# A change to a kernel

A Trainium2 kernel in Tile. Each change is traced through the code before it is run; then its result is given, and at the end why.

## The inputs

From the reference program:

~~~python
D_MODEL = 1024
BATCH = 1
SEQ = 512
DEPTH = 1
D_PLE = 256
EPS = 1e-6
GLA_HEADS = 4
GLA_DK = 64
GLA_DV = 128
GLA_LOWRANK = 16
GLA_TAU = 16.0
GLA_CHUNK = 64
GLA_QK = GLA_HEADS * GLA_DK
GLA_V = GLA_HEADS * GLA_DV
CONV_WIDTH = D_MODEL // 2
CONV_K = 3
D_MIX = GLA_V + CONV_WIDTH
IN_SPLIT_SIZES = (GLA_QK, GLA_QK, GLA_V, GLA_V, GLA_LOWRANK, CONV_WIDTH, CONV_WIDTH, CONV_WIDTH)
D_IN = sum(IN_SPLIT_SIZES)
IN_SPLIT_POINTS = tuple(int(c) for c in np.cumsum(IN_SPLIT_SIZES)[:-1])
N_GROUPS = 4
EXPERTS_PER_GROUP = 4
N_EXPERTS = N_GROUPS * EXPERTS_PER_GROUP
TOP_K = 2
D_EXPERT = D_MODEL // 2
kernel_name = "hymba_gla_shortconv_hiermoe_ple"
_drawn_inputs = setup_inputs
def setup_inputs(seed: int = 0) -> dict:
    key = jax.random.key(seed)
    ks = jax.random.split(key, 24)
    f32 = jnp.float32
    def nrm(k, shape, scale):
        return jax.random.normal(k, shape, f32) * scale
    def gain(k, shape):
        return 1.0 + 0.02 * jax.random.normal(k, shape, f32)
    L = DEPTH
    return {
        "x": nrm(ks[0], (BATCH, SEQ, D_MODEL), 1.0),
        "p": nrm(ks[1], (DEPTH, BATCH, SEQ, D_PLE), 1.0),
        "g_mix": gain(ks[2], (L, D_MODEL)),
        "w_in": nrm(ks[3], (L, D_MODEL, D_IN), D_MODEL ** -0.5),
        "w_gla_gate": nrm(ks[4], (L, GLA_LOWRANK, GLA_QK), GLA_LOWRANK ** -0.5),
        "b_gla_gate": nrm(ks[5], (L, GLA_QK), 0.1),
        "g_gla_out": gain(ks[6], (L, GLA_DV)),
        "w_conv": nrm(ks[7], (L, CONV_K, CONV_WIDTH), CONV_K ** -0.5),
        "w_out": nrm(ks[8], (L, D_MIX, D_MODEL), D_MIX ** -0.5),
        "g_moe": gain(ks[9], (L, D_MODEL)),
        "w_group": nrm(ks[10], (L, D_MODEL, N_GROUPS), D_MODEL ** -0.5),
        "b_group": nrm(ks[11], (L, N_GROUPS), 0.01),
        "w_router": nrm(ks[12], (L, D_MODEL, N_EXPERTS), D_MODEL ** -0.5),
        "b_router": nrm(ks[13], (L, N_EXPERTS), 0.01),
        "w_exp_gate": nrm(ks[14], (L, N_EXPERTS, D_MODEL, D_EXPERT), D_MODEL ** -0.5),
        "w_exp_up": nrm(ks[15], (L, N_EXPERTS, D_MODEL, D_EXPERT), D_MODEL ** -0.5),
        "w_exp_down": nrm(ks[16], (L, N_EXPERTS, D_EXPERT, D_MODEL), D_EXPERT ** -0.5),
        "g_ple": gain(ks[17], (L, D_MODEL)),
        "w_ple_gate": nrm(ks[18], (L, D_MODEL, D_MODEL), D_MODEL ** -0.5),
        "w_ple_proj": nrm(ks[19], (L, D_PLE, D_MODEL), D_PLE ** -0.5),
        "g_final": gain(ks[20], (D_MODEL,)),
    }
def setup_inputs(seed=0):
    import zlib
    import numpy as np
    out = dict(_drawn_inputs(seed))
    spreads = {}
    factors = {'b_gla_gate': 2.73,
     'g_gla_out': 5.081,
     'g_moe': 3.58,
     'b_group': 4.377,
     'b_router': 8.0,
     'g_ple': 8.0,
     'g_final': 2.952}
    for name, (base, spread) in spreads.items():
        noise = np.random.default_rng([zlib.crc32(name.encode()), seed]).standard_normal(out[name].shape)
        drawn = base * np.exp(spread * noise) if base else spread * noise
        out[name] = __import__('jax').numpy.asarray(drawn.astype(out[name].dtype))
    for name, factor in factors.items():
        out[name] = (out[name] * factor).astype(out[name].dtype)
    return out
~~~

## The kernel

This version passes the check below. Parts that the changes do not touch are left out, as marked.

~~~python
from contextlib import ExitStack
import concourse.bass as bass
import concourse.tile as tile
from concourse import mybir
from concourse.masks import make_identity
from concourse._compat import with_exitstack
F32 = mybir.dt.float32
F32R = mybir.dt.float32r
BF16 = mybir.dt.bfloat16
I32 = mybir.dt.int32
U8 = mybir.dt.uint8
AF = mybir.ActivationFunctionType
OP = mybir.AluOpType
AX = mybir.AxisListType
PSUM = bass.MemoryType.PSUM
P = 128
S = 512
D = 1024
NT = S // P
NK = D // P
# ... lines 21 to 25 left out
NE = 16
# ... lines 27 to 29 left out
DPLE = 256
EPS = 1e-6
OUT_OF_RANGE = 4096.0
CAP = 96
# ... lines 34 to 44 left out
class Stream:
    def __init__(self, nc, pool, cap):
        self.nc, self.hl, self.cap, self.rest, self.held = nc, pool, cap, 0, []
        self.free, self.specs, self.loaded, self.ready, self.live = [], [], [], [], 0
# ... lines 49 to 51 left out
    def add(self, src, r0, nk, c0, cn, c1=None, c1n=0, gain=None):
        self.specs.append((src, r0, nk, c0, cn, c1, c1n, gain))
    def slot(self, cols, dt=F32):
        at = self.free.pop(0)
        return at, at[0].tile([P, cols], dt, tag=at[1], name=at[1])
    def give(self, at):
        if len(self.held) < self.rest:
            self.held.append(at)
        else:
            while len(self.held) > self.rest:
                self.free.append(self.held.pop(0))
            self.free.append(at)
        self.load()
    def load(self, n=99, parts=1, eng=None):
        eng = eng or self.nc.sync
        while n and self.free and self.specs:
# ... lines 68 to 72 left out
            src, r0, nk, c0, cn, c1, c1n, gain = spec
            w = cn + c1n
            at, raw = self.slot(nk * w)
            v = raw.rearrange("p (k c) -> p k c", k=nk)
            rows = src[r0:r0 + nk * P, :].rearrange("(k p) c -> p k c", p=P)
            for i in range(parts):
                ks = slice(nk // parts * i, nk // parts * (i + 1))
                eng.dma_start(v[:, ks, :cn], rows[:, ks, c0:c0 + cn])
                if c1n:
                    eng.dma_start(v[:, ks, cn:], rows[:, ks, c1:c1 + c1n])
            self.loaded += [(raw, nk // 2, w, 0, None, gain), (raw, nk // 2, w, 1, at, gain)]
    def split(self, hi=None, lo=None, eng=None, later=False):
        eng = eng or self.nc.vector
        raw, n, w, i, at, gain = self.loaded.pop(0)
# ... lines 87 to 89 left out
        rw = raw[:, n * w * i:n * w * (i + 1)]
        los = []
        if gain is None:
            self.nc.scalar.copy(hi, rw)
            los.append(lambda: eng.tensor_sub(lo, rw, hi.bitcast(F32)))
        else:
            for j in range(n):
                c_, g_ = slice(j * w, (j + 1) * w), gain[:, n * i + j:n * i + j + 1]
                self.nc.scalar.activation(hi[:, c_], rw[:, c_], AF.Copy, scale=g_)
                los.append(lambda c_=c_, g_=g_: eng.scalar_tensor_tensor(
                    lo[:, c_], rw[:, c_], g_, hi[:, c_].bitcast(F32), op0=OP.mult, op1=OP.subtract))
        self.ready.append([(hi[:, j * w:(j + 1) * w], lo[:, j * w:(j + 1) * w]) for j in range(n)])
        def rest():
            for lo_ in los:
                lo_()
            if at is not None:
                self.give(at)
# ... lines 107 to 115 left out
    def take(self):
        if not self.ready:
            assert self.live < self.cap
            self.pump()
        return self.ready.pop(0)
# ... lines 121 to 123 left out
def hymba_layer(ctx, tc, x, p, g_mix, w_in, w_gla_gate, b_gla_gate, g_gla_out, w_conv, w_out,
# ... lines 125 to 128 left out
    p, w_in, w_out = p[0, 0], w_in[0], w_out[0]
    ve, se, pe, ge, sy = nc.vector, nc.scalar, nc.tensor, nc.gpsimd, nc.sync
    ctx.enter_context(tc.manual_schedule())
    def pool(stack, name, bufs, **kw):
        return stack.enter_context(tc.tile_pool(name=name, bufs=bufs, **kw))
    consts = pool(ctx, "consts", 1)
    small = pool(ctx, "small", 4)
    ring = pool(ctx, "ring", 1)
    hlp = pool(ctx, "hlp", 6)
# ... lines 138 to 144 stand in the diff
    def aux_ps(name):
        return psa.tile([P, HALF], F32, tag="aux", name=name)
    def half(i):
        return slice(i * HALF, (i + 1) * HALF)
    def tok(t):
        return slice(t * P, (t + 1) * P)
    W = Stream(nc, hlp, 6)
    def add_columns(src, c0, c1=None, c1n=0, gain=None):
        for i in range(2):
            W.add(src, HALF * i, 4, c0, HALF, c1, c1n, gain if gain is None else gain[:, 4 * i:4 * i + 4])
    xt = [ring.tile([P, 2 * D], F32, tag=f"x{i}", name=f"xs{i}") for i in range(2)]
    def X(t):
        return xt[t // 2][:, (t % 2) * D:(t % 2 + 1) * D]
    ident = consts.tile([P, P], F32, name="ident")
    ones = consts.tile([P, P], F32, name="ones")
    neghalf = consts.tile([P, 1], F32, name="neghalf")
    epst = consts.tile([P, 1], F32, name="epst")
    gmoe = consts.tile([P, D], F32, name="gmoe")
    cst = consts.tile([P, 40], F32, name="cst")
    wr = consts.tile([P, NK, 20], F32, name="wr")
    brt = consts.tile([P, 20], F32, name="brt")
    lg = consts.tile([P, NT, 20], F32, name="lg")
    later = consts.tile([P, 5, 4, 4], U8, name="later")
    ohg = consts.tile([P, NT, NG], F32, name="ohg")
# ... lines 169 to 175 stand in the diff
    def make_routing():
        small_i = dict(allow_small_or_imprecise_dtypes=True)
        ge.iota(iota1, pattern=[[1, CAP]], base=1, channel_multiplier=0, **small_i)
        ge.iota(vals[:, :, :, 0], pattern=[[0, NT], [0, NE]], base=0, channel_multiplier=1, **small_i)
        ge.iota(vals[:, :, :, 1], pattern=[[P, NT], [0, NE]], base=-int(OUT_OF_RANGE), channel_multiplier=0, **small_i)
        ge.memset(onesb, 1.0)
        ge.affine_select(trib, onesb, pattern=[[1, P]], compare_op=OP.is_gt, fill=0.0, base=0, channel_multiplier=-1)
        ge.memset(later, 0.0)
        for j in range(4):
            ge.memset(later[:, :, j, j:], 1.0)
    def norm_rows(v, junk, name):
        s2 = small.tile([P, 2], F32, tag="s2", name="s2" + name)
        se.activation(junk[0], v[:, :HALF], AF.Square, scale=D ** -0.5, accum_out=s2[:, 0:1])
        ve.scalar_tensor_tensor(junk[1], v[:, HALF:], 1.0 / D, v[:, HALF:], op0=OP.mult, op1=OP.mult,
                                accum_out=s2[:, 1:2])
        m = small.tile([P, 1], F32, tag="ms", name="ms" + name)
        ve.scalar_tensor_tensor(m, s2[:, 0:1], EPS, s2[:, 1:2], op0=OP.add, op1=OP.add)
        r = small.tile([P, 1], F32, tag="rstd", name="rs" + name)
        ge.tensor_tensor(r, m, neghalf, op=OP.pow)
        return r
    def bcast(dst, vec, n, eng=ge):
# ... lines 197 to 200 left out
    mc = pool(mx, "mc", 1)
# ... lines 202 to 204 left out
    def t2k(name, dt=F32):
        return t2.tile([P, HALF], dt, tag="t2", name=name)
    def txk(name, dt=F32):
        return tx.tile([P, HALF], dt, tag="tx", name=name)
    hTh = hp.tile([P, NK, S], F32R, name="hTh")
    hTl = hp.tile([P, NK, S], F32R, name="hTl")
    gmix = cst[:, 0:8]
    add_columns(w_in, 512, 1536, 16, gain=gmix)
    for c0 in (0, 2064, 2576, 1024, 1552):
        add_columns(w_in, c0, gain=gmix)
    for ci in range(2):
        add_columns(w_out, HALF * ci)
    def load_x(t):
# ... lines 218 to 224 stand in the diff
        n = vec.shape[-1] // P
        eng.dma_start(rows[r0:r0 + n, :], vec[0].rearrange("(k p) -> k p", p=P))
    load_row(se, 0, g_mix)
    se.preload_act_table_set("natural_log_exp_and_others")
    W.free += [(ring, f"raw{i}") for i in range(3)]
    W.load(1, 2)
    load_x(1)
    W.load(1, 2)
    load_x(2)
    load_x(3)
    for r0, vec in ((8, b_gla_gate), (10, g_gla_out), (23, g_moe), (31, g_ple)):
        load_row(sy, r0, vec)
    sy.dma_start(rows[11:23, :], w_conv[0].rearrange("j (i p) -> (j i) p", p=P))
    sy.dma_start(wg, w_gla_gate[0])
    W.load()
    make_identity(nc, ident)
    ge.memset(neghalf, -0.5)
    ve.memset(ones, 1.0)
    ge.memset(epst, EPS)
    def small_loads():
        ge.dma_start(wr[:, :, 0:4], w_group[0].rearrange("(k p) c -> p k c", p=P))
        ge.dma_start(wr[:, :, 4:20], w_router[0].rearrange("(k p) c -> p k c", p=P))
        bcast(brt[:, 0:4], b_group[0], 4)
        bcast(brt[:, 4:20], b_router[0], 16)
        bcast(gmoe, g_moe[0], D)
    bgla, ggla, wcv = cst[:, 8:10], cst[:, 10:11], cst[:, 11:23]
    def make_cst(a, b_):
        pt = aux_ps(f"pt_rows{a}")
        pe.transpose(pt[:, :b_], rows[:b_, :], ident[:b_, :b_])
        ve.tensor_copy(cst[:, a:b_], pt[:, a:b_])
    def warm(n, pw):
        for _ in range(n):
            pe.matmul(pw[:, :P], ones, ones, start=True, stop=True)
    pw = mm_ps("pw")
    def fold_gain():
        for k in range(NK):
            ge.tensor_scalar(wr[:, k, :], wr[:, k, :], cst[:, 23 + k:24 + k], None, op0=OP.mult)
    xn, rin = {}, {}
    def norm_in(t):
        xn[t] = junk = [txk(f"xn{t}_{i}") for i in range(2)]
        rin[t] = norm_rows(X(t)[:, :], junk, f"mix{t}")
    def scale_in(t):
        junk, r = xn[t], rin[t]
        se.mul(junk[0], X(t)[:, half(0)], r)
        ve.tensor_scalar(junk[1], X(t)[:, half(1)], r, None, op0=OP.mult)
    def tr_in(t):
        for i in range(2):
            pk = aux_ps(f"pk{t}_{i}")
            for k in range(4):
                pe.transpose(pk[:, tok(k)], xn[t][i][:, tok(k)], ident)
            pv = pk.rearrange("p (k t) -> p k t", k=4)
            dh, dl = hTh[:, 4 * i:4 * i + 4, tok(t)], hTl[:, 4 * i:4 * i + 4, tok(t)]
            se.copy(dh, pv)
            ve.tensor_sub(dl, pv, dh.bitcast(F32))
    masks = {b: mc.tile([P, P // 2], U8, name=f"mask{b}") for b in (1, 2, 4, 8, 16, 32, 64)}
    cmask = txk("cmask").rearrange("p (c t) -> p c t", t=P)
    def make_masks():
        mi, mj, mxo, mgt = (txk(f"mi{i}", I32)[:, :P] for i in range(4))
        ge.iota(mi, pattern=[[0, P]], base=0, channel_multiplier=1)
        ge.iota(mj, pattern=[[1, P]], base=0, channel_multiplier=0)
        ve.tensor_tensor(mxo, mi, mj, op=OP.bitwise_xor)
        ve.tensor_tensor(mgt, mj, mi, op=OP.is_gt)
        ve.tensor_tensor(mxo, mxo, mgt, op=OP.mult)
        for b, m_ in masks.items():
            ve.tensor_scalar(m_.rearrange("p (n b) -> p n b", b=b),
                             mxo.rearrange("p (n u b) -> p n u b", u=2, b=b)[:, :, 1, :], float(b), None, op0=OP.is_ge)
        ge.memset(cmask, 1.0)
        ge.memset(cmask[:, :, 0:1], 0.0)
    vt = []
    aT = txk("aT")[:RANK, :]
    at_ = [mc.tile([P, RANK], F32, name=f"at{t}") for t in range(NT)]
    def va_mm(t, pp, ks):
        for k in ks:
            wh, wl = va[k]
            for n, (a, b_) in enumerate(((hTh, wh), (hTh, wl), (hTl, wh))):
                for i in range(2):
                    pe.matmul(pp[i][:, :264], a[:, k, tok(t)], b_[:, i * 264:(i + 1) * 264],
                              start=(k + n == 0), stop=(k == NK - 1 and n == 2))
    def va_out(t, pp):
        v_ = t2k(f"v{t}")
        ve.tensor_copy(at_[t], pp[1][:, 248:264])
        se.copy(v_[:, :264], pp[0][:, :264])
        ve.tensor_copy(v_[:, 264:], pp[1][:, :248])
# ... lines 308 to 310 left out
    pp = {}
# ... lines 312 to 353 left out
    def proj_steps(names, done):
        ws, dst = [], []
        def step(k):
# ... lines 357 to 360 left out
            wh, wl = ws[k]
# ... lines 362 to 383 left out
        se.activation(ab, pz, AF.Abs, bias=bgla[:, pr:pr + 1])
# ... lines 385 to 387 left out
        se.activation(ab, ab, AF.Exp, scale=-1.0)
        se.activation(ab, ab, AF.Ln, bias=ones[:, 0:1])
# ... lines 390 to 441 left out
    def scores(b, cc):
        R = qz[lv.index(b) % 2]
        pl = aux_ps(f"pl{b}_{cc}").rearrange("p (c h t) -> p c h t", c=2, t=64)
# ... lines 445 to 456 left out
        ge.tensor_tensor(qk[pr], qT[pr], kT[pr], op=OP.mult)
    def diag(cc):
        pd = aux_ps(f"pdg{cc}")
# ... lines 460 to 467 left out
        se.activation(e, cum[pr], AF.Exp, scale=1.0 / TAU)
# ... lines 469 to 472 left out
        se.activation(kdv, kdv, AF.Exp, scale=1.0 / TAU)
        kE.append(kdv)
    def state_mul(pr):
        e = qE[pr]
        El.append(mc.tile([P, NT], F32, name=f"el{pr}"))
# ... lines 478 to 488 left out
    to, po_ = [], {}
# ... lines 490 to 505 left out
    def state(c):
        pd = aux_ps(f"pd{c}")
# ... lines 508 to 523 left out
        se.activation(osq[c], pm, AF.Ln, scale=1.0 / DV, bias=epst)
        se.activation(osq[c], osq[c], AF.Exp, scale=-0.5)
    def o_out(c):
        ve.scalar_tensor_tensor(to[c], to[c], ggla, osq[c], op0=OP.mult, op1=OP.mult)
    gla = [lambda: (diag_mul(0), diag_mul(1), lev_sub(1)), lambda: (lev_sub(2), lev_exp(1)),
           lambda: (diag(0), lev_sub(4), lev_exp(2), lev_mul(1)), lambda: diag(1)]
    for j, b in enumerate(lv):
        def first(j=j, b=b):
# ... lines 532 to 552 left out
    def u_out(i, pj):
        cus.append(mw.tile([P, S + 2], F32, tag="cu", name=f"cu{i}", bufs=4))
        ge.memset(cus[i][:, 0:2], 0.0)
        ve.tensor_mul(cus[i][:, 2:], pj, cT[i])
    def conv(i):
        cu, w_ = cus[i], [wcv[:, j * 4 + i:j * 4 + i + 1] for j in range(3)]
        ve.tensor_scalar(cT[i], cu[:, 2:], w_[2], None, op0=OP.mult)
        ve.scalar_tensor_tensor(cT[i], cu[:, 1:S + 1], w_[1], cT[i], op0=OP.mult, op1=OP.add)
        ve.scalar_tensor_tensor(cT[i], cu[:, 0:S], w_[0], cT[i], op0=OP.mult, op1=OP.add)
    y01, yc23 = {}, {}
    def y_tiles():
        y01["c"] = ring.tile([P, 2 * D], F32R, tag="raw3", name="yc01")
        y01["g"] = ring.tile([P, 2 * D], F32R, tag="raw4", name="yg01")
        for n in "hl":
            yc23[n] = [t2k(f"yc23{n}{i}", F32R) for i in range(2)]
    def conv_dst(i, n):
        return (y01["c"][:, (n == "l") * D + 256 * i:(n == "l") * D + 256 * (i + 1)],
                yc23[n][i // 2][:, 256 * (i % 2):256 * (i % 2 + 1)])
    def b_lo(i):
        for j in range(2):
            hi, lo = conv_dst(i, "h")[j], conv_dst(i, "l")[j]
            ve.tensor_sub(lo, cT[i][:, 256 * j:256 * (j + 1)], hi.bitcast(F32))
            for t in range(2):
                yTh[4 + i, 2 * j + t], yTl[4 + i, 2 * j + t] = hi[:, tok(t)], lo[:, tok(t)]
# ... lines 577 to 584 left out
    sgs = []
    def g_out(i, pj):
        sgs.append(t2k(f"sg{i}"))
        se.activation(sgs[i], pj, AF.Silu)
    def gla_out(t):
        for i in range(4):
            tv = to[t][:, tok(2 * (i % 2) + i // 2)]
            ge.tensor_tensor(tv, tv, sgs[i][:, tok(t)], op=OP.mult)
    def gla_split(t):
        if t < 2:
            yh, yl = (y01["g"][:, (2 * t + n) * HALF:(2 * t + n + 1) * HALF] for n in range(2))
        else:
            yh, yl = (t2k(f"yg{t}{n}", F32R) for n in "hl")
        se.copy(yh, to[t])
        ve.tensor_sub(yl, to[t], yh.bitcast(F32))
        for i in range(4):
            j = 2 * (i % 2) + i // 2
            yTh[i, t], yTl[i, t] = yh[:, tok(j)], yl[:, tok(j)]
# ... lines 603 to 605 left out
    W.add(w_ple_proj[0], 0, 2, 0, D)
    add_columns(w_exp_gate[0, 0], 0)
    for e in range(NE):
# ... lines 609 to 611 left out
        if e + 1 < NE:
            add_columns(w_exp_gate[0, e + 1], 0)
        for ci in range(2):
            W.add(w_exp_down[0, e], 0, 4, HALF * ci, HALF)
    sy.dma_start(xd[S:], x[:P])
# ... lines 617 to 624 left out
    pin, pTt, pT, wp, prj_, prjs = [], [], [], [], {}, []
    hilo = []
    def keep(tiles, dt):
        tiles.append(W.slot(2 * D, dt))
    def read_p():
        at, pi = W.slot(NT * DPLE)
        pi = pi.rearrange("p (t c) -> p t c", t=NT)
        sy.dma_start(pi, p.rearrange("(t p) c -> p t c", p=P))
        pin.extend((at, pi))
    def p_tr(k):
        pv = pTt[0][1].rearrange("p (k t) -> p k t", k=4)
        pt = aux_ps(f"ppt{k}")
        for t in range(NT):
            pe.transpose(pt[:, tok(t)], pin[1][:, t, tok(k)], ident)
        hh, hl = pv[:, k], pv[:, 2 + k]
        se.copy(hh, pt)
        ve.tensor_sub(hl, pt, hh.bitcast(F32))
        pT.append((hh, hl))
# ... lines 643 to 659 stand in the diff
        t, ci = divmod(i, 2)
        prj_[t, ci] = prjs[t // 2][1][:, half(2 * (t % 2) + ci)]
        se.copy(prj_[t, ci], pps_[i])
    prj.close()
    ringb = pool(ctx, "ringb", 1, side="right", reuse_waits="tile")
    for i in range(2):
        for t in range(NT):
            sy.dma_start(X(t)[:, half(i)], x[tok(t), half(i)])
# ... lines 668 to 670 left out
    def out_proj(t, ci, at=()):
        at = dict(at)
        pp = mm_ps(f"wo{t}_{ci}")
        for k in range(NK):
            if k in at:
                at[k]()
            if t == 0 and k % 2 == 0:
                wo.extend(W.take())
            wh, wl = wo[8 * ci + k]
            for n, (a, b_) in enumerate(((yTh, wh), (yTh, wl), (yTl, wh))):
# ... lines 681 to 687 stand in the diff
            pe.transpose(pt[:, tok(k)], X(t)[:, i * HALF + k * P:i * HALF + (k + 1) * P], ident)
# ... lines 689 to 709 stand in the diff
            plog[t] = mm_ps(f"plog{t}")
        pl = plog[t]
# ... lines 712 to 718 stand in the diff
        gt = rtp.tile([P, 5, 4, 4], F32, tag="gt", name=f"gt{t}")
        geq = rtp.tile([P, 5, 4, 4], F32, tag="geq", name=f"geq{t}")
        ve.tensor_tensor(gt, one, two, op=OP.is_gt)
        ve.tensor_tensor(geq, one, two, op=OP.is_ge)
        ve.copy_predicated(gt, later, geq)
        won = rtp.tile([P, 5, 4], F32, tag="won", name=f"won{t}")
        ve.tensor_reduce(won, gt, axis=AX.X, op=OP.add)
        og = ohg[:, t, :]
        ve.tensor_scalar(og, won[:, 0, :], 3.5, None, op0=OP.is_gt)
        ogb = og[:, :, None].to_broadcast([P, NG, EPG])
        ve.scalar_tensor_tensor(Aa[:, t], won[:, 1:5, :], 2.5, ogb, op0=OP.is_gt, op1=OP.mult)
        ve.scalar_tensor_tensor(Af[:, t], won[:, 1:5, :], 3.5, ogb, op0=OP.is_gt, op1=OP.mult)
    def rank(t):
        pr_ = mm_ps(f"prank{t}")
        av = Aa.rearrange("p t g e -> p t (g e)")
        for u in range(t + 1):
            pe.matmul(pr_[:, :NE], trib if u == t else onesb, av[:, u], start=(u == 0), stop=(u == t))
        ve.scalar_tensor_tensor(key[:, t], pr_[:, :NE], 1.0, av[:, t], op0=OP.add, op1=OP.mult)
        for e in range(2):
            ve.tensor_scalar(oh01[e][:, t, :], iota1, key[:, t, e:e + 1], None, op0=OP.is_equal)
# ... lines 739 to 748 stand in the diff
        if c0 == 0:
            sv = small.tile([CAP, 1], F32, tag="sv", name="sv" + name)
            ve.tensor_reduce(sv, pi[:CAP, 0:2], axis=AX.X, op=OP.add)
            if fill:
                ve.tensor_scalar(toki[:, e:e + 1], sv, OUT_OF_RANGE, S - 1.0, op0=OP.add, op1=OP.min)
# ... lines 754 to 761 stand in the diff
        cmax = rtp.tile([P, 1], F32, name="cmax", bufs=1)
        ve.tensor_reduce(cmax, pcnt[:, :NE], axis=AX.X, op=OP.max)
        ve.tensor_copy(cmaxi, cmax)
    wt = []
    sec = rtp.tile([P, NT, NE], BF16, name="sec", bufs=1)
    def weights():
        gl, el = lg[:, :, 0:4], lg[:, :, 4:20]
        gm = rtp.tile([P, NT], F32, name="gm", bufs=1)
        ve.tensor_reduce(gm, gl, axis=AX.X, op=OP.max)
        d_ = rtp.tile([P, NT, 4], F32, name="d_", bufs=1)
        ve.tensor_tensor(d_, gl, gm[:, :, None].to_broadcast([P, NT, 4]), op=OP.subtract)
        se.activation(d_, d_, AF.Exp)
        m = [rtp.tile([P, NT], F32, name=f"m{i}", bufs=1) for i in range(2)]
        wt.extend((d_, m))
        wt.append(rtp.tile([P, 5, 4, 4], F32, tag="gt", name="c_").rearrange("p a b c -> p (a b c)")[:, :NT * NE].rearrange("p (t e) -> p t e", t=NT))
        s_ = rtp.tile([P, 5, 4, 4], F32, tag="geq", name="s_").rearrange("p a b c -> p (a b c)")[:, :NT * NE].rearrange("p (t e) -> p t e", t=NT)
        wt.append(s_)
        for m_, a_ in zip(m, (Af.rearrange("p t g e -> p t (g e)"), sec)):
            ve.tensor_tensor(s_, el, a_, op=OP.mult)
# ... lines 781 to 786 stand in the diff
        ve.tensor_reduce(z_, d_, axis=AX.X, op=OP.add)
        ve.scalar_tensor_tensor(z_, m[1], 1.0, z_, op0=OP.add, op1=OP.mult)
        ve.reciprocal(cw[0], z_)
        ve.tensor_mul(cw[1], cw[0], m[1])
        for d2, a_, c2 in ((c_, Af.rearrange("p t g e -> p t (g e)"), cw[0]), (s_, sec, cw[1])):
            ve.tensor_tensor(d2, a_, c2[:, :, None].to_broadcast([P, NT, NE]), op=OP.mult)
        ve.tensor_tensor(c_, c_, s_, op=OP.add)
        for j in range(2, 5):
            ve.tensor_copy(vals[:, :, :, j], c_)
            if j < 4:
                ve.tensor_tensor(c_, c_, vals[:, :, :, j], op=OP.subtract)
    pps = [mm_ps(f"wo{t}_0") for t in range(NT)]
    for k in range(NK):
        if k % 2 == 0:
            wo.extend(W.take())
        wh, wl = wo[k]
        for t in range(NT):
            for n, (a, b_) in enumerate(((yTh, wh), (yTh, wl), (yTl, wh))):
                pe.matmul(pps[t], a[k, t], b_, start=(k + n == 0), stop=(k == NK - 1 and n == 2))
        if k % 2:
            W.done()
            W.pump()
    for t in range(NT):
# ... lines 810 to 820 stand in the diff
        if t == NT - 1:
            at[7] = lambda: logits(t, range(4))
        out_proj(t, 1, at)
        if t == 3:
            for u in range(2):
                sy.dma_start(xd[tok(u)], X(u))
        if t == 1:
            W.give((ring, "raw3"))
            W.give((ring, "raw4"))
        W.pump()
# ... lines 831 to 856 stand in the diff
    fullest()
    lo2 = W.split(later=True)
    lo1()
    mx.close()
    mo = pool(ctx, "mo", 1, reuse_waits="tile")
    rt = pool(ctx, "rt", 1, reuse_waits="tile")
    moe = ctx.enter_context(ExitStack())
    ohp = pool(moe, "ohp", 2, reuse_waits="tile")
    w2 = pool(moe, "w2", 3, reuse_waits="tile")
    xe = [mo.tile([P, D], F32, name=f"xe{i}") for i in range(2)]
    ye = [mo.tile([P, D], F32, name=f"ye{i}") for i in range(2)]
    def w2k(name, dt=F32):
        return w2.tile([P, HALF], dt, tag="w2", name=name)
    def one_hot(e, key, name, eng=ve):
        oh = ohp.tile([P, NT, CAP], BF16, tag="oh", name="oh" + name)
        for t in range(NT):
# ... lines 873 to 879 stand in the diff
        return t_[:, e:e + 1]
    def split_T(pt, name, n):
        hh, hl = (w2.tile([P, HALF if n > CAP else 4 * CAP], F32R, tag="xT", name=name + c_, bufs=10) for c_ in "hl")
        se.copy(hh[:, :4 * n], pt[:, :4 * n])
        ve.tensor_sub(hl[:, :4 * n], pt[:, :4 * n], hh[:, :4 * n].bitcast(F32))
        return [(hh[:, k * n:(k + 1) * n], hl[:, k * n:(k + 1) * n]) for k in range(4)]
    def transposed(src, name, n=CAP):
        pt = aux_ps("pt_" + name)
# ... lines 888 to 909 stand in the diff
            xh, xl = xT[k]
            for n, (a, b_) in enumerate(((xh, wh), (xh, wl), (xl, wh))):
                pe.matmul(dst, a, b_, start=(k + n == 0), stop=(k == nk - 1 and n == 2))
    def stream_mm(dst, xT, nk, then=(), ahead=True):
        then = dict(then)
        for h in range(nk // 2):
            mm3(dst, xT, W.take(), 2 * h, nk)
            W.done()
            if h in then:
                then[h]()
            if ahead:
                W.pump()
    def scatter(y_, idx):
        ge.indirect_dma_start(out=xd, out_offset=bass.IndirectOffsetOnAxis(ap=idx, axis=0), in_=y_, in_offset=None,
                              bounds_check=S + P - 1, oob_is_err=True, compute_op=OP.add)
    done = {0, 1}
# ... lines 926 to 932 stand in the diff
    def slots_oh(e):
        if e < NE and e not in oh:
            oh[e] = one_hot(e, key, f"{e}")
# ... lines 936 to 947 stand in the diff
        many = nc.values_load(cmaxi[0:1, 0:1], min_val=0, max_val=S)
        with tc.If(many > CAP, preferred_fallthrough_block=False):
# ... lines 950 to 956 stand in the diff
                    for k in range(xT.shape[-1] // CAP):
                        wk = wks[k % len(wks)]
                        sy.dma_start(wk, rows_[k * P:(k + 1) * P, c0:c0 + HALF])
                        pe.matmul(dst, xT[:, k * CAP:(k + 1) * CAP], wk, start=(k == 0),
                                  stop=(k == xT.shape[-1] // CAP - 1))
                def turned(dst, src):
                    pt = aux_ps("pt_v")
                    for k in range(4):
                        pe.transpose(pt[:, k * CAP:(k + 1) * CAP], src[:, tok(k)], ident[:CAP, :CAP])
# ... lines 966 to 977 stand in the diff
                        turned(xv[:, 4 * CAP * i:4 * CAP * (i + 1)], xr[:CAP, half(i)])
# ... lines 979 to 991 stand in the diff
    ohl = []
    def last_one_hot():
        ohl.append(w2.tile([P, 4 * CAP], F32, tag="xT", name="ohl", bufs=10))
        for t in range(NT):
            ve.tensor_scalar(ohl[0][:, t * CAP:(t + 1) * CAP], iota1, key[:, t, NE - 1:NE], None, op0=OP.is_equal)
    def last_one_hot_tr():
        pt = aux_ps("pt_ohl")
        for t in range(NT):
            pe.transpose(pt[:CAP, tok(t)], ohl[0][:, t * CAP:(t + 1) * CAP], ident)
        se.copy(ohT, pt[:CAP])
        a0, a1 = Af[:, :, NG - 1, EPG - 1], sec[:, :, NE - 1]
        c0 = rt.tile([P, NT], F32, name="cwl0")
        ve.tensor_mul(c0, cw[0], a0)
        ve.tensor_mul(cwl, cw[1], a1)
        ve.tensor_add(cwl, cwl, c0)
    def last_y(pd, ci):
        yh, yl = (yslot[0][1][:CAP, (2 * ci + i) * HALF:(2 * ci + i + 1) * HALF] for i in range(2))
        se.copy(yh, pd[:CAP])
        ylast.append((yh, yl))
        return lambda: ve.tensor_sub(yl, pd[:CAP], yh.bitcast(F32))
    def last_add(t, ci):
        pz = aux_ps(f"pz{t}_{ci}")
        for n, y_ in enumerate(ylast[ci]):
            pe.matmul(pz, ohT[:, tok(t)], y_, start=(n == 0), stop=(n == 1))
        x_ = X(t)[:, half(ci)]
        ve.scalar_tensor_tensor(x_, pz, cwl[:, t:t + 1], x_, op0=OP.mult, op1=OP.add)
    def read_x(t):
        if t % 2 == 0:
            xt[t // 2] = W.slot(2 * D)[1]
# ... lines 1021 to 1031 stand in the diff
        W.rest, W.cap = REST[e], CAPS[e]
        pus[e] = mm_ps(f"pu{e}")
        if e == 0:
            then = {0: lambda: (slots_mm(2), rows_of(2), slots_oh(3)), 1: lambda: x_tr(1, 0), 2: lambda: x_tr(1, 1),
                    3: lambda: (times_up(0), slots_mm(3), rows_of(3), slots_oh(4))}
        else:
            then = {3: lambda: (times_up(e), slots_oh(e + 4))}
        stream_mm(pus[e][:CAP], xTs[e], NK, then)
        pgs[e + 1] = mm_ps(f"pg{e + 1}")
        then = {1: lambda: h_tr(e), 3: lambda: silu(e + 1)}
        if e == NE - 2:
            then[3] = lambda: (silu(e + 1), se.preload_act_table_set("sigmoid_and_others"))
        stream_mm(pgs[e + 1][:CAP], xTs[e + 1], NK, then)
        for ci in range(2):
            pd = mm_ps(f"pd{e}_{ci}")
# ... lines 1047 to 1056 stand in the diff
    W.rest = 0
    W.cap = 6
    W.free += W.held
    W.held = []
    add_columns(w_ple_gate[0], 0, gain=cst[:, 31:39])
    W.specs[1:1] = [lambda: keep(yslot, F32R), lambda: read_x(0), lambda: read_x(1)]
    add_columns(w_ple_gate[0], HALF, gain=cst[:, 31:39])
    W.specs += [lambda: keep(hilo, F32R), lambda: keep(hilo, F32R), lambda: read_x(2), lambda: read_x(3)]
    W.specs.append(lambda: bcast(gmoe, g_final, D, sy))
    W.load()
    W.pump(2)
    pus[e] = mm_ps(f"pu{e}")
    stream_mm(pus[e][:CAP], xTs[e], NK, {3: lambda: times_up(e)}, ahead=False)
# ... lines 1070 to 1073 left out
    pds = [mm_ps(f"pd{e}_{ci}") for ci in range(2)]
    for ci in range(2):
        for h in range(2):
            mm3(pds[ci][:CAP], hTs[e], W.take(), 2 * h, 4)
# ... lines 1078 to 1083 left out
    def x2_tr(t, ci, later=False):
        pt = aux_ps(f"px2_{t}_{ci}")
        for k in range(4):
            pe.transpose(pt[:, tok(k)], X(t)[:, ci * HALF + k * P:ci * HALF + (k + 1) * P], ident)
        hh, hl = f2k(f"x2h{t}_{ci}", F32R), f2k(f"x2l{t}_{ci}", F32R)
        se.copy(hh, pt)
        x2T.setdefault(t, []).extend((hh[:, tok(k)], hl[:, tok(k)]) for k in range(4))
# ... lines 1091 to 1093 left out
    def norm_gate(t):
        junk = [(xe + ye)[t][:, half(i)] for i in range(2)]
        rp[t] = norm_rows(X(t)[:, :], junk, f"ple{t}")
    def gate(t, ci, at=()):
        at = dict(at)
        pg = mm_ps(f"pgate{t}_{ci}")
        for k in range(NK):
            if k in at:
                at[k]()
            mm3(pg, [None] * k + x2T[t][k:], wq[ci][k:k + 1], k, NK)
        sg = f2k(f"gate{t}_{ci}")
        se.activation(sg, pg, AF.Sigmoid, scale=rp[t])
        ve.tensor_mul(sg, sg, prj_[t, ci])
        x_ = X(t)[:, half(ci)]
        ve.tensor_add(x_, x_, sg)
    def final(t):
        j_ = (xe + ye)[t]
        r = norm_rows(X(t)[:, :], [j_[:, half(i)] for i in range(2)], f"fin{t}")
        for i in range(2):
            ve.scalar_tensor_tensor(j_[:, half(i)], X(t)[:, half(i)], r, gmoe[:, half(i)], op0=OP.mult, op1=OP.mult)
            sy.dma_start(out[tok(t), half(i)], j_[:, half(i)])
    wlo = [W.split(later=True)]
    ylo = last_y(pds[0], 0)
    wlo.append(W.split(later=True))
# ... lines 1118 to 1126 left out
    for h in range(2):
        wq[0] += W.take()
    def second():
        lo = x2_tr(0, 1, later=True)
        wlo = [W.split(later=True) for _ in range(2)]
# ... lines 1132 to 1134 left out
        for h in range(2):
            wq[0].extend(W.take())
# ... lines 1137 to 1148 left out
    for t in range(NT):
        n = t + 1
        at = [{}, {}]
# ... lines 1152 to 1165 left out
    xg, j_ = (xe + ye)[t - 1], (xe + ye)[t]
# ... lines 1167 to 1189 left out
    r = small.tile([P, 1], F32, tag="rstd", name="rs_last")
    ge.tensor_tensor(r, m, neghalf, op=OP.pow)
# ... lines 1192 to 1200 left out
def kernel(**inputs):
# ... lines 1202 to 1206 left out
    for name in _INS:
        a = _np.ascontiguousarray(inputs[name])
        arrays[f"in_{name}_dram"] = a
        args.append(nc.dram_tensor(f"in_{name}_dram", a.shape, mybir.dt.from_np(a.dtype), kind="ExternalInput").ap())
    for i, (shape, dtype) in enumerate(_OUTS):
        dt = mybir.dt.from_np(_np.dtype(dtype))
        args.append(nc.dram_tensor(f"out_{i}_dram", shape, dt, kind="ExternalOutput").ap())
# ... lines 1214 to 1217 left out
~~~

## The check

Each version is built for the chip and then run in the instruction-level simulator with its race detector on. The run must end, and the outputs must be finite and agree with the reference within bounds. A version can fail by a data race, a semaphore race, a deadlock, NaN or inf, wrong values, a read of memory that it has not written, or a refusal by the build. The simulator fills memory that was never written with NaN and refuses most reads of bytes that still belong to an earlier tile. Tile gives a tile its slot at its first write; tiles of one tag take their slots in the order in which the code first writes them, while other ready work may be reordered; a deadlock over slots is found when the kernel is built. The race detector takes semaphore waits and drains, with what follows from them, as order. Queue order serves between TensorE's matmuls and transposes, except in the row-tile case below; on another engine it does not order a compute instruction's write after an earlier compute instruction's read, whatever the distance. It also counts as data races, when nothing orders them, two engines on one PSUM bank and 32-partition quadrant, reads included; two matmuls from different row tiles of one tiling mode into one bank and quadrant; and two Pool instructions in which different Q7 cores both read or both write the same 16 partitions, the cores being counted from each operand's start partition. A wait on an engine's compute instruction covers its earlier compute instructions. Most reads of SBUF or PSUM bytes last written under another tensor's name are refused, padding included.

## Change 1, to the kernel above

~~~diff
--- before.py
+++ after.py
@@ -138,7 +138,7 @@
     ps = pool(ctx, "ps", 4, space=PSUM)
     psa = pool(ctx, "psa", 4, space=PSUM)
     dram = pool(ctx, "dram", 1, space=bass.MemoryType.DRAM)
-    h2d = dram.tile([S, D], F32, name="h2d")
+    xgd = dram.tile([S, D], F32, name="xgd")
     xd = dram.tile([S + P, D], F32, name="xd")
     def mm_ps(name):
         return ps.tile([P, HALF], F32, tag="mm", name=name)
@@ -169,7 +169,7 @@
     Aa, Af = (consts.tile([P, NT, NG, EPG], BF16, name=f"A{i}") for i in range(2))
     key = consts.tile([P, NT, NE], F32, name="key")
     iota1 = consts.tile([P, CAP], BF16, name="iota1")
-    vals = consts.tile([P, NT, NE, 5], BF16, name="vals")
+    vals = consts.tile([P, NT, NE, 8], BF16, name="vals")
     onesb = consts.tile([P, P], BF16, name="onesb")
     trib = consts.tile([P, P], BF16, name="trib")
     rtp = pool(ctx, "rtp", 2)
@@ -218,7 +218,7 @@
         for i in range(2):
             sy.dma_start(X(t)[:, half(i)], x[tok(t), half(i)])
     load_x(0)
-    rows = mc.tile([P, P], F32, name="rows")
+    rows = t2k("rows")[:, :P]
     wg = mc.tile([RANK, 256], F32, name="wg")
     ve.memset(rows, 0.0)
     def load_row(eng, r0, vec):
@@ -643,17 +643,19 @@
         if k == 1:
             W.give(pin[0])
     pps_ = {}
-    def ple(i):
+    def ple(j):
+        i, k = divmod(j, 2)
         t, ci = divmod(i, 2)
-        if i == 0:
-            for _ in range(2):
-                wp.extend(W.take())
-        pps_[i] = pp = mm_ps(f"pp{t}_{ci}")
-        for k in range(2):
-            (xh, xl), (wh, wl) = pT[k], wp[k]
-            for n, (a, b_) in enumerate(((xh, wh), (xh, wl), (xl, wh))):
-                pe.matmul(pp, a[:, tok(t)], b_[:, half(ci)], start=(k + n == 0), stop=(k == 1 and n == 2))
-        if i == 7:
+        if j < 2:
+            wp.extend(W.take())
+        if k == 0:
+            pps_[i] = mm_ps(f"pp{t}_{ci}")
+        (xh, xl), (wh, wl) = pT[k], wp[k]
+        for n, (a, b_) in enumerate(((xh, wh), (xh, wl), (xl, wh))):
+            pe.matmul(pps_[i], a[:, tok(t)], b_[:, half(ci)], start=(k + n == 0), stop=(k == 1 and n == 2))
+        if k:
+            ple_out(i)
+        if j == 15:
             W.done(2)
             W.give(pTt[0][0])
     def ple_out(i):
@@ -681,7 +683,9 @@
                 pe.matmul(pp, a[k, t], b_, start=(k + n == 0), stop=(k == NK - 1 and n == 2))
         xv = X(t)[:, half(ci)]
         ve.tensor_add(xv, xv, pp)
-    x1T, h2, s2m, rs_moe = {}, {}, {}, {}
+    x1T, xg, s2m = {}, {}, {}
+    junk = [t2k(f"junk{i}") for i in range(2)]
+    rsm = rtp.tile([P, NT], F32, name="rsm", bufs=1)
     def x1_tr(t, i):
         pt = mm_ps(f"px_{t}_{i}")
         for k in range(4):
@@ -689,21 +693,21 @@
         x1T[t, i] = mw.tile([P, HALF], F32, tag="cu", name=f"x1T{t}{i}", bufs=4)
         se.copy(x1T[t, i], pt)
     def square0(t):
-        h2[t] = h2[0] if t == 3 else [t2k(f"h2_{t}_{i}") for i in range(2)]
         s2m[t] = small.tile([P, 2], F32, tag="s2", name=f"s2moe{t}")
-        se.activation(h2[t][0], X(t)[:, half(0)], AF.Square, scale=D ** -0.5, accum_out=s2m[t][:, 0:1])
+        se.activation(junk[0], X(t)[:, half(0)], AF.Square, scale=D ** -0.5, accum_out=s2m[t][:, 0:1])
     def square1(t):
         v = X(t)[:, half(1)]
-        ve.scalar_tensor_tensor(h2[t][1], v, 1.0 / D, v, op0=OP.mult, op1=OP.mult, accum_out=s2m[t][:, 1:2])
+        ve.scalar_tensor_tensor(junk[1], v, 1.0 / D, v, op0=OP.mult, op1=OP.mult, accum_out=s2m[t][:, 1:2])
         m = small.tile([P, 1], F32, tag="ms", name=f"msmoe{t}")
         ve.scalar_tensor_tensor(m, s2m[t][:, 0:1], EPS, s2m[t][:, 1:2], op0=OP.add, op1=OP.add)
-        rs_moe[t] = small.tile([P, 1], F32, tag="rstd", name=f"rsmoe{t}")
-        ge.tensor_tensor(rs_moe[t], m, neghalf, op=OP.pow)
-    def norm_moe(t):
-        for i in range(2):
-            ve.scalar_tensor_tensor(h2[t][i], X(t)[:, half(i)], rs_moe[t], gmoe[:, half(i)],
-                                    op0=OP.mult, op1=OP.mult)
-            sy.dma_start(h2d[tok(t), half(i)], h2[t][i])
+        ge.tensor_tensor(rsm[:, t:t + 1], m, neghalf, op=OP.pow)
+    def gained(t, i):
+        if t < 2:
+            xg[t, i] = t2k(f"xg{t}_{i}")
+        else:
+            xg[t, i] = xg[t - 2, i]
+        ve.tensor_mul(xg[t, i], X(t)[:, half(i)], gmoe[:, half(i)])
+        sy.dma_start(xgd[tok(t), half(i)], xg[t, i])
     plog = {}
     def logits(t, ks=range(NK)):
         if 0 in ks:
@@ -712,7 +716,7 @@
         for k in ks:
             pe.matmul(pl[:, :20], x1T[t, k // 4][:, tok(k % 4)], wr[:, k, :], start=(k == 0), stop=(k == NK - 1))
         if NK - 1 in ks:
-            ve.scalar_tensor_tensor(lg[:, t, :], pl[:, :20], rs_moe[t], brt, op0=OP.mult, op1=OP.add)
+            ve.scalar_tensor_tensor(lg[:, t, :], pl[:, :20], rsm[:, t:t + 1], brt, op0=OP.mult, op1=OP.add)
     def route(t):
         lv_ = lg[:, t, :].rearrange("p (s j) -> p s j", j=4)
         one, two = lv_[:, :, :, None].to_broadcast([P, 5, 4, 4]), lv_[:, :, None, :].to_broadcast([P, 5, 4, 4])
@@ -739,10 +743,10 @@
     oh01 = [rtp.tile([P, NT, CAP], BF16, name=f"oh{i}", bufs=1) for i in range(2)]
     toki = rtp.tile([CAP, NE], I32, name="toki", bufs=1)
     rowi = rtp.tile([CAP, NE], I32, name="rowi", bufs=1)
-    sw = rtp.tile([CAP, NE], F32, name="sw", bufs=1)
+    sw = rtp.tile([CAP, NE, 2], F32, name="sw", bufs=1)
     pslot = rtp.tile([P, 1], F32, name="pslot", bufs=1)
     ge.iota(pslot, pattern=[[0, 1]], base=S, channel_multiplier=1, allow_small_or_imprecise_dtypes=True)
-    def slots(e, oh, vals, toki, rowi, sw, name, c0=0, c1=5, fill=False):
+    def slots(e, oh, vals, toki, rowi, sw, name, c0=0, c1=8, fill=False):
         pi = aux_ps(f"pslot{name}_{c0}")
         for t in range(NT):
             pe.matmul(pi[:CAP, c0:c1], oh[:, t, :], vals[:, t, e, c0:c1], start=(t == 0), stop=(t == NT - 1))
@@ -754,8 +758,8 @@
             else:
                 ve.tensor_scalar(toki[:, e:e + 1], sv, OUT_OF_RANGE, None, op0=OP.add)
             ve.tensor_scalar(rowi[:, e:e + 1], sv, OUT_OF_RANGE, pslot[:CAP], op0=OP.add, op1=OP.min)
-        if c1 == 5:
-            ve.tensor_reduce(sw[:, e:e + 1], pi[:CAP, 2:5], axis=AX.X, op=OP.add)
+        if c1 == 8:
+            ve.tensor_reduce(sw[:, e], pi[:CAP, 2:8].rearrange("p (w j) -> p w j", j=3), axis=AX.X, op=OP.add)
     cmaxi = rtp.tile([P, 1], I32, name="cmaxi", bufs=1)
     cw = [rtp.tile([P, NT], F32, name=f"cw{i}", bufs=1) for i in range(2)]
     def fullest():
@@ -781,6 +785,13 @@
             ve.tensor_reduce(m_, s_, axis=AX.X, op=OP.add)
         ve.tensor_sub(m[1], m[1], m[0])
         se.activation(m[1], m[1], AF.Exp)
+    def norms():
+        r3 = rtp.tile([P, NT, 3], BF16, name="r3", bufs=1)
+        for j in range(3):
+            ve.tensor_copy(r3[:, :, j], rsm)
+            if j < 2:
+                ve.tensor_tensor(rsm, rsm, r3[:, :, j], op=OP.subtract)
+        ve.tensor_copy(vals[:, :, :, 5:8], r3[:, :, None, :].to_broadcast([P, NT, NE, 3]))
     def weights2():
         d_, m, c_, s_ = wt
         z_ = rtp.tile([P, NT], F32, name="z_", bufs=1)
@@ -810,11 +821,11 @@
         xv = X(t)[:, half(0)]
         ve.tensor_add(xv, xv, pps[t])
     for t in range(NT):
-        at = {1: lambda: (square0(t), x1_tr(t, 0))}
+        at = {1: lambda: (square0(t), x1_tr(t, 0), gained(t, 0))}
         if t:
             at[2] = lambda: (square1(t - 1), x1_tr(t - 1, 1))
             at[3] = lambda: logits(t - 1)
-            at[4] = lambda: (route(t - 1), norm_moe(t - 1))
+            at[4] = lambda: (route(t - 1), gained(t - 1, 1))
             at[6] = lambda: rank(t - 1)
         if t in (1, 2):
             at[5] = lambda: p_tr(t - 1)
@@ -831,26 +842,26 @@
     t = NT - 1
     W.done(4)
     lo0 = W.split(later=True)
+    ple(0)
     x1_tr(t, 1)
     square1(t)
-    lo0()
-    ple(0)
-    norm_moe(t)
+    gained(t, 1)
     for u in range(2, NT):
         sy.dma_start(xd[tok(u)], X(u))
+    lo0()
+    ple(1)
+    ple(2)
     logits(t, range(4, NK))
     lo1 = W.split(later=True)
-    ple(1)
-    ple_out(0)
-    ple(2)
+    for j in range(3, 6):
+        ple(j)
     route(t)
-    ple_out(1)
     rank(t)
+    ple(6)
+    for e in range(2):
+        slots(e, oh01[e], vals, toki, rowi, sw, f"{e}", 0, 2, fill=True)
     ve.tensor_tensor(sec, Aa.rearrange("p t g e -> p t (g e)"), Af.rearrange("p t g e -> p t (g e)"),
                      op=OP.subtract)
-    ple_out(2)
-    for e in range(2):
-        slots(e, oh01[e], vals, toki, rowi, sw, f"{e}", 0, 2, fill=True)
     pcnt = mm_ps("pcnt")
     for t in range(NT):
         pe.matmul(pcnt[:, :NE], onesb, Aa.rearrange("p t g e -> p t (g e)")[:, t], start=(t == 0), stop=(t == NT - 1))
@@ -873,7 +884,7 @@
             eng.tensor_scalar(oh[:, t, :], iota1, key[:, t, e:e + 1], None, op0=OP.is_equal)
         return oh
     def gather(x_, idx):
-        ge.indirect_dma_start(out=x_, out_offset=None, in_=h2d,
+        ge.indirect_dma_start(out=x_, out_offset=None, in_=xgd,
                               in_offset=bass.IndirectOffsetOnAxis(ap=idx, axis=0),
                               bounds_check=S - 1, oob_is_err=False)
     def col(t_, e):
@@ -888,22 +899,22 @@
         for k in range(4):
             pe.transpose(pt[:, k * n:(k + 1) * n], src[:n, tok(k)], ident[:n, :n])
         return split_T(pt, name, n)
-    for e in range(2):
-        gather(xe[e][:CAP], col(toki, e))
-    W.free += [(ring, f"x{i}") for i in range(2)]
+    x0 = ring.tile([P, 2 * D], F32, tag="x0", name="xe_0")
+    gather(x0[:CAP, :D], col(toki, 0))
+    gather(xe[1][:CAP], col(toki, 1))
+    W.free.append((ring, "x1"))
     W.load()
-    for i in range(3, 6):
-        ple(i)
+    for j in range(7, 11):
+        ple(j)
     weights()
-    for i in range(3, 6):
-        ple_out(i)
     se.preload_act_table_set("silu_and_others")
+    norms()
     lo2()
-    xT = transposed(xe[0][:, half(0)], "xT0a") + transposed(xe[0][:, half(1)], "xT0b")
-    for i in range(6, 8):
-        ple(i)
-        ple_out(i)
     weights2()
+    for j in range(11, 16):
+        ple(j)
+    xT = transposed(x0[:, half(0)], "xT0a") + transposed(x0[:, half(1)], "xT0b")
+    W.give((ring, "x0"))
     def mm3(dst, xT, ws, k0, nk):
         for i, (wh, wl) in enumerate(ws):
             k = k0 + i
@@ -926,7 +937,7 @@
     xTs, hTs, sgs, pgs, pus = {0: xT}, {}, {}, {}, {}
     def silu(e):
         sgs[e] = w2k(f"sg{e}")
-        se.activation(sgs[e][:CAP], pgs[e][:CAP], AF.Silu)
+        se.activation(sgs[e][:CAP], pgs[e][:CAP], AF.Silu, scale=sw[:, e, 1:2])
     def x_tr(e, i):
         if e < NE:
             xTs.setdefault(e, []).extend(transposed(xe[e % 2][:, half(i)], f"xT{e}_{i}"))
@@ -936,12 +947,12 @@
     def slots_mm(e):
         if e < NE and e not in done:
             done.add(e)
-            slots(e, oh[e], vals, toki, rowi, sw, f"{e}")
+            slots(e, oh[e], vals, toki, rowi, sw, f"{e}", fill=(e < 4))
     def rows_of(e):
         if e < NE:
             gather(xe[e % 2][:CAP], col(toki, e))
     def times_up(e):
-        ve.tensor_mul(sgs[e][:CAP], sgs[e][:CAP], pus[e][:CAP])
+        ve.scalar_tensor_tensor(sgs[e][:CAP], pus[e][:CAP], sw[:, e, 1:2], sgs[e][:CAP], op0=OP.mult, op1=OP.mult)
     def h_tr(e):
         hTs[e] = transposed(sgs[e], f"hT{e}")
     def overflow(free_x):
@@ -950,7 +961,7 @@
             with tc.For_i(0, NE, 1) as ei:
                 ke = rt.tile([P, NT], F32, name="ke")
                 ve.tensor_copy(ke, key[:, :, bass.ds(ei, 1)].rearrange("p t o -> p (t o)"))
-                va_ = rt.tile([P, NT, 5], BF16, name="va_")
+                va_ = rt.tile([P, NT, 8], BF16, name="va_")
                 ve.tensor_copy(va_, vals[:, :, bass.ds(ei, 1), :].rearrange("p t o c -> p t (o c)"))
                 def product(dst, xT, w, c0, wks):
                     rows_ = w[0, bass.ds(ei, 1)].rearrange("o r c -> (o r) c")
@@ -966,12 +977,11 @@
                     ve.tensor_copy(dst, pt[:, :4 * CAP])
                 xr, xv, hv, yv = xe[free_x], ye[0][:, :8 * CAP], ye[0][:, :4 * CAP], ye[1][:CAP]
                 sv, wa, wb = xr[:CAP, :HALF], xr[:, HALF:], ye[0][:, HALF:]
-                for rep in range(1, -(-S // CAP)):
-                    kb = rt.tile([P, NT], F32, name="kb")
-                    ve.tensor_scalar(kb, ke, float(-CAP * rep), None, op0=OP.add)
+                with tc.For_i(1, -(-S // CAP), 1):
+                    ve.tensor_scalar(ke, ke, float(-CAP), None, op0=OP.add)
                     tk, rw = rt.tile([CAP, 1], I32, name="tk"), rt.tile([CAP, 1], I32, name="rw")
-                    wv = rt.tile([CAP, 1], F32, name="wv")
-                    slots(0, one_hot(0, kb[:, :, None], f"v{rep}"), va_[:, :, None, :], tk, rw, wv, f"v{rep}")
+                    wv = rt.tile([CAP, 1, 2], F32, name="wv")
+                    slots(0, one_hot(0, ke[:, :, None], "v"), va_[:, :, None, :], tk, rw, wv, "v")
                     ge.memset(xr, 0.0)
                     gather(xr[:CAP], tk)
                     for i in range(2):
@@ -979,13 +989,13 @@
                     pgv, puv = mm_ps("pgv"), mm_ps("puv")
                     product(pgv[:CAP], xv, w_exp_gate, 0, [wa])
                     product(puv[:CAP], xv, w_exp_up, 0, [wa])
-                    se.activation(sv, pgv[:CAP], AF.Silu)
-                    ve.tensor_mul(sv, sv, puv[:CAP])
+                    se.activation(sv, pgv[:CAP], AF.Silu, scale=wv[:, 0, 1:2])
+                    ve.scalar_tensor_tensor(sv, puv[:CAP], wv[:, 0, 1:2], sv, op0=OP.mult, op1=OP.mult)
                     turned(hv, sv)
                     for ci in range(2):
                         pdv = mm_ps("pdv")
                         product(pdv[:CAP], hv, w_exp_down, HALF * ci, [wa, wb])
-                        ve.tensor_scalar(yv[:, half(ci)], pdv[:CAP], wv, None, op0=OP.mult)
+                        ve.tensor_scalar(yv[:, half(ci)], pdv[:CAP], wv[:, 0, 0:1], None, op0=OP.mult)
                     scatter(yv, rw)
     ohT = rt.tile([CAP, S], F32R, name="ohT")
     cwl = rt.tile([P, NT], F32, name="cwl")
@@ -1021,11 +1031,12 @@
         sy.dma_start(X(t), xd[tok(t)])
     yslot = []
     ylast = []
+    def first_weights():
+        for e in range(2):
+            slots(e, oh01[e], vals, toki, rowi, sw, f"{e}", 2, 8)
     pgs[0] = mm_ps("pg0")
     W.pump(1)
-    stream_mm(pgs[0][:CAP], xTs[0], NK, {3: lambda: silu(0)})
-    for e in range(2):
-        slots(e, oh01[e], vals, toki, rowi, sw, f"{e}", 2, 5)
+    stream_mm(pgs[0][:CAP], xTs[0], NK, {2: first_weights, 3: lambda: silu(0)})
     overflow(0)
     oh = {2: one_hot(2, key, "2", ve)}
     for e in range(NE - 1):
@@ -1047,10 +1058,10 @@
             y_ = ye[e % 2][:CAP, half(ci)]
             if ci == 0:
                 first = last_one_hot if e == NE - 4 else lambda: slots_mm(e + 4)
-                then = {0: first, 1: lambda: se.activation(y_, pd[:CAP], AF.Copy, scale=sw[:, e:e + 1])}
+                then = {0: first, 1: lambda: se.activation(y_, pd[:CAP], AF.Copy, scale=sw[:, e, 0:1])}
             else:
                 then = {0: lambda: (x_tr(e + 2, 0), last_one_hot_tr() if e == NE - 4 else None),
-                        1: lambda: (se.activation(y_, pd[:CAP], AF.Copy, scale=sw[:, e:e + 1]), x_tr(e + 2, 1), rows_of(e + 4))}
+                        1: lambda: (se.activation(y_, pd[:CAP], AF.Copy, scale=sw[:, e, 0:1]), x_tr(e + 2, 1), rows_of(e + 4))}
             stream_mm(pd[:CAP], hTs[e], 4, then, ahead=(e < NE - 2 or ci == 0))
         scatter(ye[e % 2][:CAP], col(rowi, e))
     e = NE - 1
~~~

### Trace

1. The hunks, in diff order.
 - `h2d` becomes `xgd`, same shape.
 - `vals` grows from 5 to 8 columns in `consts`, +384 bytes per partition.
 - `rows` moves from `mc` to a `t2` slot.
 - `ple` runs in 16 half steps, calling `ple_out` itself; it touches `mm` banks, `wp`, `W`.
 - `h2` and `rs_moe` become `junk`, `xg` and `rsm`. `norm_moe` becomes `gained`, which stores x times gain without the norm.
 - `sw` becomes [CAP, NE, 2]; `slots` defaults to `c1=8`.
 - `norms` is new and writes `vals[..., 5:8]`.
 - The order after the last out projection changes.
 - Expert 0 gathers into ring tag `x0`, given to `W` later.
 - `silu` and `times_up` apply the norm from `sw[:, e, 1:2]`; `fill` covers e < 4.
 - The overflow repeat loop becomes a nested `For_i`; `ke` is updated in place.
 - `first_weights` moves into the first gate stream.
 - Down-projection scales read `sw[:, e, 0:1]`.

2. Algebra. Before, the row was x·r·g. Now the row is x·g, and r must enter gate and up once each. `AF.Silu, scale=sw[:, e, 1:2]` gives silu(r·pg), since the Trainium skill's ScalarE page states func(scale·in + bias). `times_up` forms (pu·r)·sg. The product is silu(r·pg)·r·pu, as before. The last expert uses `cwl`, built from `cw` only, while its gate and up go through the same two functions, so r enters there too. The logits still use `rsm[:, t:t+1]`. Closed.

3. Splitting r. `norms` copies `rsm` to bf16, subtracts, copies again, subtracts, copies: j = 0, 1, 2, three parts of 8 significant bits, about fp32. Does it destroy `rsm` before a reader? The last reader is the `logits(t, range(4, NK))` step for t = 3, well before `norms()`. `vals[:, :, :, 5:8]` is [P, 4, 16, 3] against `r3[:, :, None, :]` broadcast to the same shape: three free dimensions. Closed.

4. `slots`. With (0, 2), the matmul writes and the reduce reads columns 0:2. With (2, 8), columns 2:8 are written, viewed as w = 2, j = 3, and reduced to `sw[:, e]` [CAP, 2]: columns 2..4 give the combine weight and 5..7 give r. This matches `vals` j in 2..4 from `weights2` and 5..7 from `norms`. In the overflow, `wv` is [CAP, 1, 2] with e = 0, which fits. All PSUM columns read are written under that tile.

5. Is `sw` written before its first reader? `first_weights` runs at h = 2 of the pg0 stream and `silu(0)` at h = 3. It covers e = 0 and 1. `slots_mm(2)` and `slots_mm(3)` run in e = 0's up stream, before `silu(2)` in e = 1. Trip e = 7 computes slots 11, and e = 11 computes 15. `vals` columns 2..7 are complete since `weights2` and `norms` precede. Closed.

6. Unwritten rows of `xe[0]`. Expert 0 no longer fills `xe[0]`; expert 2 is its first regular gather. An out-of-bounds index would leave the row unwritten. `fill=(e < 4)` turns 4096 into min(4096, 511) = 511 for e = 2, so all 96 rows are written. Expert 3 is filled too; from e = 4 on, stale rows are finite. An empty slot has r = 0 and weight 0, giving silu(0) = 0. The overflow memsets `xr` first. Expert 0's gather fills `x0[:CAP, :D]`, exactly what the two transposes read.

7. Ring slot `x0`. The new tile replaces `xt[0]`, whose readers include `sy.dma_start(xd[tok(u)], X(u))` for u = 0, 1. Those come earlier in the code, so the gather waits on their release. `W.free` receives only `x1`; `x0` follows by `W.give` after the transposes, with `rest` = 0, so it goes to `free` and loads. Nothing between takes a piece except `wp`, already taken. No cycle.

8. Does `ple(0)` now take a piece whose low part is not written? `lo0 = W.split(later=True)` appends to `ready` before its low part runs, and `ple(0)` now precedes `lo0()`. Count pieces: w_out has 4 specs, 8 pieces (0..7), and w_ple_proj pieces 8 and 9. `pps` takes 0..3 and does 4 `done`. `out_proj(0, 1)` takes 4..7, held until `W.done(4)`. The cap is 6, so two more may be live, and the pumps of the four t trips have room for 8 and 9; raw3 and raw4 are given back at t = 1. So `ready` should be [8, 9] when `lo0` appends piece 10, and `ple(0)` and `ple(1)` pop 8 and 9. The same count gives pieces 10, 11, 12 for `lo0..lo2`, and the old order popped two with only `lo0` completed. The body of `pump` is left out, so this rests on the cap arithmetic.

9. PSUM `mm`, four slots. With wo3_1 held since before, the first-write order from plog3 on is plog3, pp0, px_3_1, pp1, pp2, prank3, pp3, pcnt. pp1 needs one of wo3_1, pp0 or px_3_1 freed, all with readers issued before. pp2 needs one of those left, plog3 or pp1, all with readers issued earlier. pp3 stays open from `ple(6)` to `ple(7)` across `pcnt` and the aux matmuls. Each has its own bank, so no other group's start flag clears its bits. No slot waits on a later instruction.

10. Tag `t2`. The old code used six tiles (h2 for t = 0, 1, 2). The new one has `junk` 2 plus `xg` 4, also six. `xg[2, i]` reuses `xg[0, i]` under one name, so its write waits for the DMA that read it. `X(t)` half 0 is complete before `gained(t, 0)`, and half 1 before `gained(t - 1, 1)`. `rows` takes one early slot; its readers are the `make_cst` transposes, whose calls are left out, as is the `bufs` of `t2`. Only the written `[:, :P]` is read.

11. Overflow. `For_i(1, 6, 1)` runs 5 trips. `ke` loses 96 each: 96, 192, ..., 480, the old `float(-CAP * rep)`. `ke` is reloaded per expert outside the inner loop. Unselected keys only get more negative, and `iota1` starts at 1. `xe[0]` may get its first write inside the `If`; `ye[0]` and `ye[1]` had that position already, and if the branch is skipped expert 2's gather writes first.

12. Legality. The up multiply has one PSUM input, one SBUF tensor and a [CAP, 1] SBUF scalar, within the PSUM page's one-PSUM-input limit for VectorE. The Pool pow writes SBUF only. Growth is a few hundred bytes, with 512 given back by `rows` in `mc`.

13. Weighing. No printed line gives a fault. The riskiest access is the `wl` of `wp` in `ple(0)` before `lo0()`; it closes by the cap of 6 with four w_out pieces held, leaving `ready` at the two w_ple_proj pieces. Next is the added early `t2` tile, whose release is in left-out lines; it would show as a deadlock at build. The forecast is that the version passes.

Verdict before the run: it passes the check (chance of passing: 85 in 100).

### Result

The version passed the check. It also gave the right result on a Trainium2 chip.

## Why change 1 passed

A near version read memory that it had not written, or went out of bounds:

~~~text
RuntimeError: Attempt to read data for sbuf tensor sw_1740 (id: 213) accessed memory that's uninitialized
~~~

From that version to this one:

~~~diff
--- before.py
+++ after.py
@@ -909,11 +909,11 @@
     weights()
     se.preload_act_table_set("silu_and_others")
+    norms()
     lo2()
-    norms()
+    weights2()
     for j in range(11, 16):
         ple(j)
     xT = transposed(x0[:, half(0)], "xT0a") + transposed(x0[:, half(1)], "xT0b")
     W.give((ring, "x0"))
-    weights2()
     def mm3(dst, xT, ws, k0, nk):
         for i, (wh, wl) in enumerate(ws):
@@ -1032,9 +1032,10 @@
     yslot = []
     ylast = []
+    def first_weights():
+        for e in range(2):
+            slots(e, oh01[e], vals, toki, rowi, sw, f"{e}", 2, 8)
     pgs[0] = mm_ps("pg0")
     W.pump(1)
-    stream_mm(pgs[0][:CAP], xTs[0], NK, {3: lambda: silu(0)})
-    for e in range(2):
-        slots(e, oh01[e], vals, toki, rowi, sw, f"{e}", 2, 8)
+    stream_mm(pgs[0][:CAP], xTs[0], NK, {2: first_weights, 3: lambda: silu(0)})
     overflow(0)
     oh = {2: one_hot(2, key, "2", ve)}
~~~

The change moves each token's norm out of the gathered row and into a per-slot scale. `silu` now reads `sw[:, e, 1:2]`, where it formerly read only PSUM. That read comes at the end of the gate stream, much earlier than the old first use of `sw` in the down projection.

For experts 0 and 1, the early `slots` calls cover columns 0 and 1 only. They skip the branch `if c1 == 8:`, so they write no part of `sw`. The first write comes from `first_weights`, which runs `slots(..., 2, 8)`.

The line that keeps this right is `{2: first_weights, 3: lambda: silu(0)}`. `stream_mm` calls `then[2]` before `then[3]`, so the write of `sw[:, 0]` stands before its read and Tile sees a read after a write.

In the near version the stream had only `{3: lambda: silu(0)}`, and the `slots` loop came after it. The scale operand of `silu(0)` was then unwritten, and the message names the tensor: `sw_1740` "accessed memory that's uninitialized". The message does not name the reader; `silu(0)` is the likely one, as it is the first reader in the code.

Later experts are covered by `slots_mm(2)` and `slots_mm(3)` in expert 0's up stream, then by `slots_mm(e + 4)`.

The trace in hindsight. The forecast was right. Step 5 decided it: it puts `first_weights` at h = 2 and `silu(0)` at h = 3, which is the difference from the near one that the message turns on; the moved `weights2()` does not write `sw`. Step 4 supports it with the column ranges of `slots`.



Step 13 ranked the low part of `wp` as the riskiest access, while the near run shows that the first read of `sw` was the closer risk.

Step 8 rested on the left-out body of `pump`. Step 10 rested on the unprinted `bufs` of `t2` and the unprinted `make_cst` calls. Step 7 assumed that `rest` was still 0. The pass shows no failure from any of these three.

To carry over. When a factor moves from the data into a per-slot scale, find the new first reader of the scale tile and check that the helper call which writes those columns stands before it in the code, for the first experts as well as the steady ones.
